# Feed-forward stage: PSUM banks of the up products, row sums moved to the vector engine, the final down pass, and an earlier prelude prefetch

A Trainium2 kernel in Tile, reviewed for correctness before it was run.

## The reference

~~~python
import jax
import jax.numpy as jnp
from jax import lax
import numpy as np
D_MODEL = 1024
BATCH = 1
SEQ = 2048
DEPTH = 1
CTX_LEN = 256
GRID_W = 64
RET_HEADS = 4
RET_DK = 128
RET_DV = 128
RET_CHUNK = 128
RET_W = RET_HEADS * RET_DV
RET_SCALE = RET_DK ** -0.5
ATT_HEADS = 8
ATT_KV_HEADS = 2
ATT_GROUP = ATT_HEADS // ATT_KV_HEADS
ATT_HD = 64
ATT_W = ATT_HEADS * ATT_HD
ATT_SCALE = ATT_HD ** -0.5
Q_BLOCK = 128
MIX_W = RET_W + ATT_W
D_FF = 4 * D_MODEL
ROPE_BASE = 10000.0
EPS = 1e-6
RQ_OFF = 0
RK_OFF = RQ_OFF + RET_HEADS * RET_DK
RV_OFF = RK_OFF + RET_HEADS * RET_DK
RG_OFF = RV_OFF + RET_W
AQ_OFF = RG_OFF + RET_W
AK_OFF = AQ_OFF + ATT_W
AV_OFF = AK_OFF + ATT_KV_HEADS * ATT_HD
D_IN = AV_OFF + ATT_KV_HEADS * ATT_HD
SPLIT_IDX = [RK_OFF, RV_OFF, RG_OFF, AQ_OFF, AK_OFF, AV_OFF]
kernel_name = "hybrid_retention_gqa_dit_layer"
def _rmsnorm(x, g):
    xf = x.astype(jnp.float32)
    y = xf * lax.rsqrt(jnp.mean(xf * xf, axis=-1, keepdims=True) + EPS)
    return (y * g.astype(jnp.float32)).astype(x.dtype)
def _modulate(h, shift, scale):
    return h * (1 + scale) + shift
def _freqs(n_pairs):
    return ROPE_BASE ** (-jnp.arange(n_pairs, dtype=jnp.float32) / n_pairs)
def _apply_rope(x, cos, sin):
    x1, x2 = jnp.split(x, 2, axis=-1)
    return jnp.concatenate([x1 * cos - x2 * sin, x1 * sin + x2 * cos], axis=-1).astype(x.dtype)
def _heads(t, n_heads):
    B, L, W = t.shape
    return t.reshape(B, L, n_heads, W // n_heads).transpose(0, 2, 1, 3)
def _retention_chunkwise(q, k, v, log_gamma, s0):
    B, H, L, dk = q.shape
    dv = v.shape[-1]
    n_chunks = L // RET_CHUNK
    def chunks(t):
        return jnp.moveaxis(t.reshape(B, H, n_chunks, RET_CHUNK, t.shape[-1]), 2, 0)
    idx = jnp.arange(RET_CHUNK, dtype=jnp.float32)
    lg = log_gamma.astype(jnp.float32)[:, None]
    rel = idx[:, None] - idx[None, :]
    intra = jnp.where(rel >= 0, jnp.exp(lg[:, :, None] * jnp.maximum(rel, 0.0)), 0.0)
    q_dec = jnp.exp(lg * (idx + 1.0))[:, :, None]
    k_dec = jnp.exp(lg * (RET_CHUNK - 1.0 - idx))[:, :, None]
    c_dec = jnp.exp(lg * RET_CHUNK)[:, :, None]
    def step(state, qkv):
        qf, kf, vf = (t.astype(jnp.float32) for t in qkv)
        scores = jnp.einsum('bhid,bhjd->bhij', qf, kf) * intra
        o = (jnp.einsum('bhij,bhjv->bhiv', scores, vf)
             + jnp.einsum('bhid,bhdv->bhiv', qf, state) * q_dec)
        state = state * c_dec + jnp.einsum('bhjd,bhjv->bhdv', kf * k_dec, vf)
        return state, o
    s_fin, o = lax.scan(step, s0, (chunks(q), chunks(k), chunks(v)))
    o = jnp.moveaxis(o, 0, 2).reshape(B, H, L, dv)
    return o, s_fin
def _retention_final_state(k, v, log_gamma):
    L = k.shape[2]
    pos = jnp.arange(L, dtype=jnp.float32)
    w = jnp.exp(log_gamma.astype(jnp.float32)[:, None] * (L - 1.0 - pos))
    return jnp.einsum('bhld,bhlv->bhdv', k.astype(jnp.float32) * w[:, :, None], v.astype(jnp.float32))
def _flip(t):
    return jnp.flip(t, axis=2)
def _bidir_retention(q, k, v, log_gamma, s0_fwd, s0_bwd):
    o_f, s_f = _retention_chunkwise(q, k, v, log_gamma[0], s0_fwd)
    o_b, s_b = _retention_chunkwise(_flip(q), _flip(k), _flip(v), log_gamma[1], s0_bwd)
    return o_f + _flip(o_b), s_f, s_b
def _ret_out(o, gate, gn_g):
    B, H, L, dv = o.shape
    mu = jnp.mean(o, axis=-1, keepdims=True)
    var = jnp.mean(jnp.square(o - mu), axis=-1, keepdims=True)
    o = ((o - mu) * lax.rsqrt(var + EPS)).transpose(0, 2, 1, 3).reshape(B, L, H * dv)
    o = o * gn_g.astype(jnp.float32)
    return (o * jax.nn.silu(gate.astype(jnp.float32))).astype(gate.dtype)
def _dense_attention(q, k, v):
    s = jnp.einsum('bqkgd,bskd->bkgqs', q, k).astype(jnp.float32) * ATT_SCALE
    p = jax.nn.softmax(s, axis=-1).astype(v.dtype)
    return jnp.einsum('bkgqs,bskd->bqkgd', p, v)
def _latent_attention(q, k_lat, v_lat, k_ctx, v_ctx):
    B, L = q.shape[:2]
    k_all = jnp.concatenate([k_ctx, k_lat], axis=1)
    v_all = jnp.concatenate([v_ctx, v_lat], axis=1)
    qb = jnp.moveaxis(q.reshape(B, L // Q_BLOCK, Q_BLOCK, ATT_KV_HEADS, ATT_GROUP, ATT_HD), 1, 0)
    o = lax.map(lambda qblk: _dense_attention(qblk, k_all, v_all), qb)
    return jnp.moveaxis(o, 0, 1).reshape(B, L, ATT_W)
def _sqrelu_mlp(h, w1, w2):
    return jnp.square(jax.nn.relu(h @ w1)) @ w2
def _layer(x, xc, c_act, cc_act, w_mod, b_mod, norm1_g, norm2_g, w_in, w_out,
           ret_log_rate, ret_gn_g, q_norm_g, k_norm_g, w_ff1, w_ff2,
           ret_cs, att_cs, ctx_out):
    B, L, _ = x.shape
    Lc = xc.shape[1]
    mod = (c_act @ w_mod + b_mod)[:, None, :]
    mod_c = (cc_act @ w_mod + b_mod)[None, None, :]
    sh1, sc1, g1, sh2, sc2, g2 = jnp.split(mod, 6, axis=-1)
    csh1, csc1, cg1, csh2, csc2, cg2 = jnp.split(mod_c, 6, axis=-1)
    log_gamma = jnp.log1p(-jnp.exp(ret_log_rate.astype(jnp.float32)))
    h = _modulate(_rmsnorm(x, norm1_g), sh1, sc1)
    hc = _modulate(_rmsnorm(xc, norm1_g), csh1, csc1)
    rq, rk, rv, rg, aq, ak, av = jnp.split(h @ w_in, SPLIT_IDX, axis=-1)
    if ctx_out:
        crq, crk, crv, crg, caq, cak, cav = jnp.split(hc @ w_in, SPLIT_IDX, axis=-1)
    else:
        crk, crv = jnp.split(hc @ w_in[:, RK_OFF:RG_OFF], 2, axis=-1)
        cak, cav = jnp.split(hc @ w_in[:, AK_OFF:D_IN], 2, axis=-1)
    crk_h = _heads(crk, RET_HEADS) * RET_SCALE
    crv_h = _heads(crv, RET_HEADS)
    if ctx_out:
        zeros = jnp.zeros((B, RET_HEADS, RET_DK, RET_DV), jnp.float32)
        ret_c, s_f, s_b = _bidir_retention(_heads(crq, RET_HEADS), crk_h, crv_h, log_gamma, zeros, zeros)
    else:
        s_f = _retention_final_state(crk_h, crv_h, log_gamma[0])
        s_b = _retention_final_state(_flip(crk_h), _flip(crv_h), log_gamma[1])
    rq_h = _apply_rope(_heads(rq, RET_HEADS), *ret_cs)
    rk_h = _apply_rope(_heads(rk, RET_HEADS), *ret_cs) * RET_SCALE
    ret, _, _ = _bidir_retention(rq_h, rk_h, _heads(rv, RET_HEADS), log_gamma, s_f, s_b)
    ret = _ret_out(ret, rg, ret_gn_g)
    q = _apply_rope(_rmsnorm(aq.reshape(B, L, ATT_HEADS, ATT_HD), q_norm_g), *att_cs)
    k = _apply_rope(_rmsnorm(ak.reshape(B, L, ATT_KV_HEADS, ATT_HD), k_norm_g), *att_cs)
    v = av.reshape(B, L, ATT_KV_HEADS, ATT_HD)
    kc = _rmsnorm(cak.reshape(B, Lc, ATT_KV_HEADS, ATT_HD), k_norm_g)
    vc = cav.reshape(B, Lc, ATT_KV_HEADS, ATT_HD)
    att = _latent_attention(q.reshape(B, L, ATT_KV_HEADS, ATT_GROUP, ATT_HD), k, v, kc, vc)
    x = x + g1 * (jnp.concatenate([ret, att], axis=-1) @ w_out)
    h2 = _modulate(_rmsnorm(x, norm2_g), sh2, sc2)
    x = x + g2 * _sqrelu_mlp(h2, w_ff1, w_ff2)
    if ctx_out:
        ret_c = _ret_out(ret_c, crg, ret_gn_g)
        qc = _rmsnorm(caq.reshape(B, Lc, ATT_KV_HEADS, ATT_GROUP, ATT_HD), q_norm_g)
        att_c = _dense_attention(qc, kc, vc).reshape(B, Lc, ATT_W)
        xc = xc + cg1 * (jnp.concatenate([ret_c, att_c], axis=-1) @ w_out)
        hc2 = _modulate(_rmsnorm(xc, norm2_g), csh2, csc2)
        xc = xc + cg2 * _sqrelu_mlp(hc2, w_ff1, w_ff2)
    return x, xc
def setup_inputs(seed: int = 0) -> dict:
    key = jax.random.key(seed)
    ks = jax.random.split(key, 17)
    f32 = jnp.float32
    nrm = lambda k, shape, s: jax.random.normal(k, shape, f32) * s
    base_rate = -(5.0 + jnp.arange(RET_HEADS, dtype=f32)) * np.float32(np.log(2.0))
    return {
        "x": nrm(ks[0], (BATCH, SEQ, D_MODEL), 1.0),
        "c": nrm(ks[1], (BATCH, D_MODEL), 1.0),
        "ctx": nrm(ks[2], (BATCH, CTX_LEN, D_MODEL), 1.0),
        "c_ctx": nrm(ks[3], (D_MODEL,), 1.0),
        "w_mod": nrm(ks[4], (DEPTH, D_MODEL, 6 * D_MODEL), 0.01),
        "b_mod": nrm(ks[5], (DEPTH, 6 * D_MODEL), 0.02),
        "norm1_g": 1.0 + nrm(ks[6], (DEPTH, D_MODEL), 0.02),
        "norm2_g": 1.0 + nrm(ks[7], (DEPTH, D_MODEL), 0.02),
        "w_in": nrm(ks[8], (DEPTH, D_MODEL, D_IN), D_MODEL ** -0.5),
        "w_out": nrm(ks[9], (DEPTH, MIX_W, D_MODEL), MIX_W ** -0.5),
        "ret_log_rate": base_rate[None, None, :] + nrm(ks[10], (DEPTH, 2, RET_HEADS), 0.05),
        "ret_gn_g": 1.0 + nrm(ks[11], (DEPTH, RET_W), 0.02),
        "q_norm_g": 1.0 + nrm(ks[12], (DEPTH, ATT_HD), 0.02),
        "k_norm_g": 1.0 + nrm(ks[13], (DEPTH, ATT_HD), 0.02),
        "w_ff1": nrm(ks[14], (DEPTH, D_MODEL, D_FF), D_MODEL ** -0.5),
        "w_ff2": nrm(ks[15], (DEPTH, D_FF, D_MODEL), D_FF ** -0.5),
        "final_norm_g": 1.0 + nrm(ks[16], (D_MODEL,), 0.02),
    }
def reference(x, c, ctx, c_ctx, w_mod, b_mod, norm1_g, norm2_g, w_in, w_out,
              ret_log_rate, ret_gn_g, q_norm_g, k_norm_g, w_ff1, w_ff2, final_norm_g):
    L = x.shape[1]
    ROWS = L // GRID_W
    t = jnp.arange(L, dtype=jnp.float32)
    ret_ang = t[:, None] * _freqs(RET_DK // 2)
    ret_cs = (jnp.cos(ret_ang), jnp.sin(ret_ang))
    row = jnp.repeat(jnp.arange(ROWS, dtype=jnp.float32), GRID_W)
    col = jnp.tile(jnp.arange(GRID_W, dtype=jnp.float32), ROWS)
    af = _freqs(ATT_HD // 4)
    att_ang = jnp.concatenate([row[:, None] * af, col[:, None] * af], axis=-1)[:, None, :]
    att_cs = (jnp.cos(att_ang), jnp.sin(att_ang))
    c_act = jax.nn.silu(c)
    cc_act = jax.nn.silu(c_ctx)
    xc = ctx
    for l in range(DEPTH):
        x, xc = _layer(x, xc, c_act, cc_act, w_mod[l], b_mod[l], norm1_g[l], norm2_g[l],
                       w_in[l], w_out[l], ret_log_rate[l], ret_gn_g[l], q_norm_g[l], k_norm_g[l],
                       w_ff1[l], w_ff2[l], ret_cs, att_cs, l < DEPTH - 1)
    return _rmsnorm(x, final_norm_g)
_drawn_inputs = setup_inputs
def setup_inputs(seed=0):
    import zlib
    import numpy as np
    out = dict(_drawn_inputs(seed))
    spreads = {}
    factors = {'ctx': 4.538,
     'c_ctx': 7.475,
     'norm1_g': 8.0,
     'norm2_g': 8.0,
     'ret_gn_g': 8.0,
     'q_norm_g': 8.0,
     'k_norm_g': 8.0,
     'final_norm_g': 2.86}
    for name, (base, spread) in spreads.items():
        noise = np.random.default_rng([zlib.crc32(name.encode()), seed]).standard_normal(out[name].shape)
        drawn = base * np.exp(spread * noise) if base else spread * noise
        out[name] = jnp.asarray(drawn.astype(out[name].dtype))
    for name, factor in factors.items():
        out[name] = (out[name] * factor).astype(out[name].dtype)
    return out
~~~

## The kernel before

This version passed the check below.

Parts that the change does not touch are left out, as marked.

~~~python
import math
from contextlib import ExitStack
import numpy as np
import concourse.bass as bass
import concourse.tile as tile
from concourse import mybir
from concourse._compat import with_exitstack
from concourse.masks import make_identity
F32 = mybir.dt.float32
F32R = mybir.dt.float32r
F16 = mybir.dt.float16
BF16 = mybir.dt.bfloat16
I32 = mybir.dt.int32
AF = mybir.ActivationFunctionType
ALU = mybir.AluOpType
AX = mybir.AxisListType
PSUM = bass.MemoryType.PSUM
DRAM = bass.MemoryType.DRAM
P = 128
D = 1024
KT = D // P
SEQ = 2048
CTX = 256
NT = SEQ // P
NC = CTX // P
NK = NT + NC
H = 4
CH = 128
HD = 64
DFF = 4096
EPS = 1e-6
RSC = 128.0 ** -0.5
PSHIFT = 8
EARLY = 1
ROW = 8192.0
VW = 2 * HD + 1
POOL_PAIRS = (0, 2, 4, 6, 7)
C_RQ, C_RK, C_RV, C_RG, C_AQ, C_AKV = 0, 512, 1024, 1536, 2048, 2560
# ... lines 39 to 43 left out
def layer_kernel(ctx: ExitStack, tc: tile.TileContext, a: dict, out: bass.AP):
    nc = tc.nc
    mm = nc.tensor.matmul
    const = ctx.enter_context(tc.tile_pool(name="const", bufs=1, reuse_waits="tile"))
    dram = ctx.enter_context(tc.tile_pool(name="dram", bufs=1, space=DRAM))
    ident = const.tile([P, P], F32, name="ident")
    make_identity(nc, ident)
    def split(hi, lo, src, eng=None):
        nc.scalar.activation(hi, src, AF.Copy)
        (eng or nc.vector).tensor_tensor(lo, src, f32(hi), op=ALU.subtract)
    def split16(hi, lo, src, eng=None):
        nc.scalar.activation(hi, src, AF.Copy)
        (eng or nc.vector).tensor_tensor(lo, src, hi, op=ALU.subtract)
    half = const.tile([P, 8], F32, name="half")
    nc.gpsimd.memset(half, -0.5)
    def rsqrt(pool, src, n, scale, tag):
        v, y = (pool.tile([P, 8], F32, name=f"r{x}_{tag}", tag=f"r{x}")[:, :n] for x in "vy")
# ... lines 61 to 63 left out
    def scratch(name, n, shape, dtype=F32):
        return [dram.tile(shape, dtype, name=f"{name}{i}", tag=f"{name}{i}") for i in range(n)]
# ... lines 66 to 71 left out
    av_d = dram.tile([P, 2, NK, HD], F32, name="av", tag="av")
    sf_d = scratch("sf", NT, [P, 512])
    vm_d = dram.tile([P], F32, name="vm", tag="vm")
    sm_d = dram.tile([P, 6], F32, name="smd", tag="smd")
    g1_d = [dram.tile([D], F32, name=f"g1d{i}", tag=f"g1d{i}") for i in range(2)]
# ... lines 77 to 80 left out
    gs_d = dram.tile([D], F32, name="gs", tag="gs")
    gate_d = [dram.tile([D], F32, name=f"gate{r}", tag=f"gate{r}") for r in range(2)]
    a1 = const.tile([P, 2, KT], F32, name="a1")
    s1 = const.tile([P, 2, KT], F32, name="s1")
    a2 = const.tile([P, KT], F32, name="a2")
    s2 = const.tile([P, KT], F32, name="s2")
    wmx = const.tile([P, 88], F32, name="wmx")
    sc1 = const.tile([P, 1], F32, name="sc1")
    scu = const.tile([P, 1], F32, name="scu")
    sc2 = const.tile([P, 1], F32, name="sc2")
    gns = const.tile([P, 2], F32, name="gns")
    sco = const.tile([P, 1], F32, name="sco")
# ... lines 93 to 96 left out
    kp = keep.enter_context(tc.tile_pool(name="kp", bufs=1, reuse_waits="tile"))
    ks = kp.tile([P, 2, NK * P], F16, name="ks")
    wv = kp.tile([P, 2, NK, VW + 1], F16, name="wv")
    inv = kp.tile([P, 1], F32, name="inv")
    dT, tf, tb = (kp.tile([P, 4, P], F32, name=n) for n in ("dT", "tf", "tb"))
    kd = kp.tile([P, 2, 4], F32, name="kd")
    cd = kp.tile([P, 2, 4], F32, name="cd")
    class Group:
# ... lines 105 to 107 left out
        def load(self, pool=None, tag="qr", bufs=4):
            self.qr = (pool or qp).tile([P, 2, 4, P], F16, name="qr", tag=tag, bufs=bufs)
# ... lines 110 to 114 left out
        def minima(self, pool):
            tag = f"nm{self.n}" if self.n < EARLY else "nm"
            self.nm = pool.tile([P, 2, 2, 5], F32, name="nm", tag=tag)
        def piece(self, i, pool=None, tag="mp"):
            m = self.m[i] = (pool or psS).tile([P, 512], F32, name="mp", tag=tag)
# ... lines 120 to 140 left out
        def turn(self):
            self.m = psS.tile([P, 4, P], F32, name="mp", tag="mp")
# ... lines 143 to 149 left out
        def scores(self, kt):
            ps = self.s[kt] = psS.tile([P, 512], F32, name="st", tag="st")
# ... lines 152 to 155 left out
        def exp(self, kt):
            if kt % 2 == 0:
                self.p[kt // 2] = pp.tile([P, 2, 512], F32, name="p32", tag="p32")
            nc.scalar.activation(self.p[kt // 2][:, kt % 2], self.s.pop(kt), AF.Exp, scale=HD**-0.5)
        def cast(self, j):
            hi = self.hi[j] = pp.tile([P, 2, 512], F16, name="phi", tag="phi")
            nc.scalar.activation(hi, self.p[j], AF.Copy)
        def low(self, j, i=None):
            if i in (None, 0):
                self.lo[j] = pp.tile([P, 2, 512], F16, name="plo", tag="plo")
# ... lines 166 to 170 left out
        def values(self, j):
            if j == 0:
                self.o = [psV.tile([P, 2, VW], F32, name=f"o{b}", tag=f"o{b}") for b in range(2)]
# ... lines 174 to 184 left out
        def evacuate(self):
            self.so = op.tile([P, 4, VW], F32, name="so", tag="so")
            nc.scalar.activation(self.so[:, :2], self.o[0], AF.Copy)
            nc.scalar.activation(self.so[:, 2:], self.o[1], AF.Copy)
        def invert(self):
            self.r = sm.tile([P, 4], F32, name="r", tag="r")
# ... lines 191 to 200 left out
    with ExitStack() as st:
        xp = st.enter_context(tc.tile_pool(name="xp", bufs=4, reuse_waits="tile"))
        tp = st.enter_context(tc.tile_pool(name="tp", bufs=4, reuse_waits="tile"))
        hp = st.enter_context(tc.tile_pool(name="hp", bufs=1, reuse_waits="tile"))
        wp = st.enter_context(tc.tile_pool(name="wp", bufs=6, reuse_waits="tile"))
        sg = st.enter_context(tc.tile_pool(name="sg", bufs=2, reuse_waits="tile"))
        op = st.enter_context(tc.tile_pool(name="op", bufs=2, reuse_waits="tile"))
        sm = st.enter_context(tc.tile_pool(name="sm", bufs=3, reuse_waits="tile"))
        one = st.enter_context(tc.tile_pool(name="one", bufs=1, reuse_waits="tile"))
        psM = st.enter_context(tc.tile_pool(name="psM", bufs=2, space=PSUM, reuse_waits="tile"))
        psT = st.enter_context(tc.tile_pool(name="psT", bufs=2, space=PSUM, reuse_waits="tile"))
        psO = st.enter_context(tc.tile_pool(name="psO", bufs=3, space=PSUM, reuse_waits="tile"))
        st.enter_context(tc.manual_schedule())
        ORDER = [C_RV, C_RK, C_AKV, C_AQ, C_RG, C_RQ]
        TILES = [("c", i) for i in range(NC)] + [("l", i) for i in range(NT)]
# ... lines 216 to 221 left out
        STEPS = ("dma", "mm", "turn", "copy", "work", "mix", "extra", "store")
# ... lines 223 to 225 left out
        cc = one.tile([P, KT, 2], F32, name="cc")
        cst = one.tile([P, KT, 2, 16], F32, name="cst", tag="macc")
        ones = one.tile([P, 32], F32, name="ones")
        n1 = one.tile([P, KT], F32, name="n1")
        n2 = one.tile([P, KT], F32, name="n2")
        g2 = one.tile([P, 2, 2, HD], F32, name="g2")
        gnb = one.tile([P, 512], F32, name="gnb")
        bk = one.tile([P, KT], F32, name="bk")
        lgp = one.tile([P, 10], F32, name="lgp")
        def columns(b, n):
            ps = psT.tile([P, 4, P], F32, name="psx", tag="psx")
# ... lines 237 to 240 left out
        class Modulation:
            W = 2 * P
# ... lines 243 to 245 left out
            def load(self, k):
                n = 2 + self.q * 4 + k // 2
                self.w[k] = hp.tile([P, 2, 2, self.W], F32, name=f"wm{n}", tag=f"h{n}")
# ... lines 249 to 252 left out
            def product(self, k):
                if k == 0:
                    self.ps = psM.tile([P, 512], F32, name="mpm", tag="mp")
# ... lines 256 to 264 left out
            def shift_and_scale(self):
                f = slice(2 * self.q, 2 * self.q + 2)
                scale = sm.tile([P, 2, 2], F32, name="sc", tag="sc")
# ... lines 268 to 273 left out
                m, b = sm.tile([P, 2, 2], F32, name="hb", tag="hb"), bk[:, f]
# ... lines 275 to 283 left out
        def later_rows(j, use, qs):
            x = {}
            def load(i, k):
                w = x[i, k] = sg.tile([P, 2, 512], F32, name="wmr", tag="wmr")
                src = a["w_mod"][0, k * P : (k + 2) * P, (j + i) * 512 : (j + i + 1) * 512]
                nc.sync.dma_start(w, src.rearrange("(k p) n -> p k n", p=P))
            def add(i, k):
                w = x.pop((i, k))
                if k == 0:
                    x["acc"] = one.tile([P, 512], F32, name="macc", tag="macc")
# ... lines 294 to 299 left out
            def sums(i):
                if i == 0:
                    x["ps"] = psM.tile([P, 512], F32, name="mps", tag="mps", bufs=1)
                mm(x["ps"][32 * i : 32 * i + 32], ones, x["acc"], start=True, stop=True)
            def biases():
                b = x["b"] = op.tile([P, 512], F32, name="mrow", tag="xs", bufs=3)
# ... lines 306 to 338 left out
        def load_x(m):
            kind, i = TILES[m]
            x = xs[m] = xp.tile([P, D], F32, name=f"x_{kind}{i}", tag="x")
            src = a["ctx"] if kind == "c" else a["x"]
            nc.sync.dma_start(x, src[0, i * P : (i + 1) * P, :])
        def squares(m):
            xs["ss", m] = ss = sm.tile([P, 1], F32, name="ss", tag="ss")
            junk = tp.tile([P, D], BF16, name="junk", tag="junk", bufs=1)
# ... lines 347 to 352 left out
        def turn_h(m, p):
            if p == 0:
                hs[m] = hp.tile([P, 2, KT, P], F16, name=f"h{m}", tag=f"h{m}")
            ps = ts[m, p] = psT.tile([P, 4, P], F32, name="psx", tag="psx")
            for j in range(4):
                nc.tensor.transpose(ps[:, j], xs[m][:, (4 * p + j) * P : (4 * p + j + 1) * P], ident)
        def modulate(m, p):
            c, f = (1 if TILES[m][0] == "c" else 0), slice(4 * p, 4 * p + 4)
            t = tp.tile([P, 4, P], F32, name="t", tag="t")
# ... lines 362 to 384 left out
        class Weights:
            def __init__(self, col, width):
                self.col, self.width, self.raw, self.parts = col, width, {}, {}
            def fetch(self, k):
                if k == 0:
                    self.sums = sm.tile([P, KT], F32, name="ws", tag="ws", bufs=2)
                w = self.raw[k] = sg.tile([P, 2, 512], F32, name="wst", tag="wst", bufs=4)
                src = a["w_in"][0, k * P : (k + 2) * P, self.col : self.col + self.width]
                nc.sync.dma_start(w[:, :, : self.width], src.rearrange("(k p) n -> p k n", p=P))
            def bound(self, k):
                for r in range(2):
                    junk = tp.tile([P, D], BF16, name="junk", tag="junk", bufs=1)
                    to = self.sums[:, k + r : k + r + 1]
                    nc.scalar.activation(junk[:, : self.width], self.raw[k][:, r, : self.width], AF.Abs, accum_out=to)
            def greatest(self):
                m = self.m = sm.tile([P, KT + 2], F32, name="wm8", tag="wm8", bufs=2)
                e = m[:, KT : KT + 1]
                self.x = one.tile([P, P], F32, name="wmb", tag="wmb")
# ... lines 403 to 405 left out
            def spread(self):
                self.ps = psT.tile([P, 4, P], F32, name="psx", tag="psx")[:, 0]
# ... lines 408 to 416 left out
            def split(self, k):
                hi = wp.tile([P, 2, 512], F16, name="whi", tag="whi")
                lo = wp.tile([P, 2, 512], F16, name="wlo", tag="wlo")
# ... lines 420 to 439 left out
        def balance(g):
            m = sm.tile([P, 4], F32, name="gm", tag="gm", bufs=1)
# ... lines 442 to 453 left out
        class Row:
# ... lines 455 to 507 left out
            def products(self, half):
                if half == 0:
                    self.ps = psO.tile([P, 512], F32, name="pso", tag="pso")
# ... lines 511 to 517 left out
            def evacuate(self):
                self.x = op.tile([P, 512], F32, name="xs", tag="xs", bufs=3)[:, : self.w.width]
# ... lines 520 to 524 left out
            def table(self, src, d):
                self.tb = op.tile([P, 2, d], F32, name=f"tb{d}", tag=f"tb{d}")
# ... lines 527 to 529 left out
            def rope(self, h, d):
                x = self.x[:, : h * d].rearrange("p (h d) -> p h d", h=h)
                if h == 2:
                    self.kn = op.tile([P, 2, 2, HD], F32, name="kn", tag="kn")
# ... lines 534 to 537 left out
                    t1, t2 = (op.tile([P, 2, HD], F32, name=n, tag=n) for n in ("k1", "k2"))
                else:
                    t1, t2 = (tp.tile([P, 512], F32, name=n, tag="t") for n in ("t1", "t2"))
# ... lines 541 to 547 left out
            def rope_add(self):
# ... lines 549 to 554 left out
                self.y = op.tile([P, 512], F32, name="ys", tag="ys")
                y = self.y.rearrange("p (h d) -> p h d", h=t1.shape[1])
                nc.vector.tensor_tensor(y, t1, t2, op=ALU.add)
            def turn(self):
                self.pt = psT.tile([P, 4, P], F32, name="psx", tag="psx")
                for h in range(4):
                    nc.tensor.transpose(self.pt[:, h], self.y[:, h * P : (h + 1) * P], ident)
            def turned(self):
                self.z = op.tile([P, 512], F32, name="zs", tag="zs")
# ... lines 564 to 566 left out
            def gate(self):
                self.y = op.tile([P, 512], F32, name="ys", tag="ys")
# ... lines 569 to 572 left out
            def head_squares(self, h):
                self.sq = tp.tile([P, 512], F32, name="sq", tag="t")[:, : h * HD]
                nc.scalar.activation(self.sq, self.x[:, : h * HD], AF.Square)
            def head_sums(self, h):
                self.ss = sm.tile([P, h], F32, name=f"hs{h}", tag=f"hs{h}")
# ... lines 578 to 585 left out
            def split_turned(self):
                self.z = op.tile([P, 2, 4, P], F16, name="qhl", tag="zs")
# ... lines 588 to 591 left out
            def high_key(self):
                kh = op.tile([P, 2, HD], F16, name="kh", tag="kh", bufs=1)
                nc.scalar.activation(kh, self.y, AF.Copy)
                nc.vector.tensor_tensor(self.kn[:, :, 1], self.y, kh, op=ALU.subtract)
            def turn_key(self):
                self.pt = psT.tile([P, 4, P], F32, name="psx", tag="psx")
# ... lines 598 to 603 left out
        def value_parts(q0):
            x = {}
            def load():
                nc.vector.memset(wv[:, :, :, HD : HD + 1], 1.0)
                for i in range(3):
                    x[i] = xp.tile([P, 2, 6, HD], F32, name="vn", tag="x")
                    nc.sync.dma_start(x[i], av_d[:, :, 6 * i : 6 * i + 6])
                w = xp.tile([P, P + 8], F32, name="vma", tag="x")
# ... lines 612 to 621 left out
            def read():
                nc.sync.dma_start(x["m"], vm_d.partition_broadcast(P))
            def scale():
                e = x["e"]
                nc.vector.tensor_reduce(e, x["m"], axis=AX.X, op=ALU.max)
# ... lines 627 to 643 left out
        def maxima(i, q):
            x = {}
            def load():
                w = x[0] = sg.tile([P, D], F32, name="wm", tag="wm")
# ... lines 648 to 654 left out
            def greatest():
# ... lines 656 to 658 left out
                else:
                    junk = tp.tile([P, D], BF16, name="junk", tag="junk", bufs=1)
# ... lines 661 to 663 left out
        def ff_scales(q0):
            x = {}
            def load():
                w = x["w"] = xp.tile([P, D], F32, name="fs", tag="x")
                x["m"] = w[:, 6:774]
                for i in range(2):
                    x["g", i] = xp.tile([P, D], F32, name="fg", tag="x")
# ... lines 671 to 684 left out
            def scales():
                b = x["b"] = sm.tile([P, 16], F32, name="fsb", tag="fsb", bufs=1)
# ... lines 687 to 732 left out
            def output_gate(i):
                b = x["b"]
                h = x["h", i] = xp.tile([P, D], F32, name="fh", tag="x")
# ... lines 736 to 750 left out
        def decay_tables(q0, q1):
            x = {}
            def load():
                x["rel"] = sg.tile([P, 4, P], F32, name="rel", tag="wm")
                nc.sync.dma_start(x["rel"], a["rel"])
                w = x["w"] = sg.tile([P, D], F32, name="dw", tag="wm")
# ... lines 757 to 804 left out
        def forward_states(c, q):
            x = {}
            def load():
                x["k"] = sg.tile([P, 2, 512], F32, name="rkv", tag="wm")
                for i, src in enumerate((rk_d, rv_d)):
                    nc.sync.dma_start(x["k"][:, i], src[c])
            def weigh():
                x["w"] = sg.tile([P, 4, P], F32, name="rkw", tag="wmr")
                k = x["k"][:, 0].rearrange("p (h d) -> p h d", h=4)
                nc.gpsimd.tensor_tensor(x["w"], k, bc(kd[:, 0].unsqueeze(2), [P, 4, P]), op=ALU.mult)
            def product():
                x["ps"] = psM.tile([P, 4, P], F32, name="mpr", tag="mps", bufs=1)
# ... lines 817 to 819 left out
            def update():
                old = states.get("s")
                s = states["s"] = sg.tile([P, 4, P], F32, name="rst", tag="wst", bufs=4)
# ... lines 823 to 835 left out
            if c > 0:
                at(q + 1, "store", store)
        def first_maxima(n, pool, tag, bufs, q_load, qs):
            g = groups[n]
            at(q_load, "dma", g.load, pool, tag, bufs)
# ... lines 841 to 865 left out
        rows = sg.tile([P, D], F32, name="rows", tag="wm")
# ... lines 867 to 931 left out
    def pool(stack, name, bufs=1, **kw):
        return stack.enter_context(tc.tile_pool(name=name, bufs=bufs, reuse_waits="tile", **kw))
# ... lines 934 to 943 left out
    ks2 = vp.tile([P, 2, NK * P], F16, name="ks2")
    unit = vp.tile([P, 1], F32, name="unit")
# ... lines 946 to 948 left out
    zeros = vp.tile([P, P], F16, name="zeros")
    nc.vector.memset(zeros, 0.0)
    mts = [vp.tile([P, 4, P], F32, name=f"mt{i}") for i in range(2)]
# ... lines 952 to 958 left out
    def bank(i, shape=(P, 4, P)):
        return psX.tile(list(shape), F32, name=f"bank{i}", tag=f"bank{i}")
# ... lines 961 to 973 left out
    def rsqrt_chain(src, n, scale, tag, chain=chain, eps=EPS):
        v, y = (sm.tile([P, n], F32, name=f"c{x}_{tag}", tag=f"c{x}_{tag}") for x in "vy")
# ... lines 976 to 978 left out
    LAG = 22
# ... lines 980 to 1015 left out
    BUFS = {"orv": 3, "ork": 2, "okw": 2, "oo": 2, "sb": 2, "ma": 2}
    wo = rp.tile([P, KT, 2, D], F16, name="wo")
    def room_tile(tag, dtype=F32, shape=(P, 512)):
        return rp.tile(list(shape), dtype, name=tag, tag=tag, bufs=BUFS.get(tag, 1))
    RF, R0 = 35, 66
    rets = {}
    def retention(k0):
# ... lines 1023 to 1068 left out
        def stats(c, hs):
            if 0 in hs:
                x["st", c] = sm.tile([P, 4, 6], F32, name="bn", tag="bn")
                x["mv", c] = sm.tile([P, 4, 2], F32, name="mv", tag="mv")
# ... lines 1073 to 1076 left out
        def root(c):
            mv = x["mv", c]
            r = x["r", c] = rsqrt_chain(mv[:, :, 1], 4, gns[:, 0:1], "gn", eps=gns[:, 1:2])
            mr = x["mr", c] = sm.tile([P, 4], F32, name="mr", tag="mr")
# ... lines 1081 to 1132 left out
    def output_weights(k0):
        w_ = {}
        def gates(i):
            g = w_["g", i] = xp.tile([P, D], F32, name="g1b", tag="hb", bufs=2)
            nc.sync.dma_start(g, g1_d[i].partition_broadcast(P))
        def fetch(k, n):
            w = xp.tile([P, 2, 512], F32, name="wos", tag="xr", bufs=3)
# ... lines 1140 to 1153 left out
        for i in range(2 * KT):
            k, n = i % KT, i // KT
            j = k0 + 4 + 4 * i
            if i % 2 == 0:
                on(k0 + 1 if i == 0 else j - 5, "dma", fetch, k, n)
            on(j, "late", gate, k, n)
            on(j + 1, "late", part, k, n, 0)
            on(j + 2, "late", part, k, n, 1)
    PLACES = (0, 1, 2, 3, 5, 6, 7, 8, 11, 12, 13, 14, 16, 17, 18, 19)
    def output_tile(t, k, last):
        y = {}
        def fetch_x():
            y["x"] = xp.tile([P, D], F32, name="xr", tag="xr", bufs=3)
# ... lines 1167 to 1172 left out
        def part(w, i):
# ... lines 1174 to 1176 left out
            else:
                nc.vector.tensor_tensor(y[w, 1], y["ps"], y[w, 0], op=ALU.subtract)
        def product(n, k):
            if k == 0:
# ... lines 1181 to 1191 left out
        def square(n):
            if n == 0:
                y["ss"] = sm.tile([P, 2], F32, name="ss", tag="ss")
            c = slice(n * 512, (n + 1) * 512)
            junk = xp.tile([P, 512], F32, name="junk", tag="u")
# ... lines 1197 to 1211 left out
        def modulate(q):
            s = slice(4 * q, 4 * q + 4)
            u = y["u", q] = xp.tile([P, 4, P], F32, name="u", tag="u")
            nc.vector.tensor_tensor(u, y["ps"], bc(a2[:, s].unsqueeze(2), [P, 4, P]), op=ALU.mult)
        def shift_(q):
            s = slice(4 * q, 4 * q + 4)
            u = y["u", q]
            nc.gpsimd.tensor_tensor(u, u, bc(s2[:, s].unsqueeze(2), [P, 4, P]), op=ALU.add)
        def store_h(q):
            nc.sync.dma_start(h2_d[t][:, 4 * q : 4 * q + 4], y["u", q])
# ... lines 1222 to 1227 left out
        on(k - 2, "dma", fetch_x)
        places = PLACES
        if last:
            places = (-6, -5, -4, -3, 0, 1, 2, 3, -1, -1, 0, 0, 4, 5, 6, 7)
        for j, at in enumerate(places):
            on(k + at, "pe", product, j // 8, j % 8)
        on(k + places[7] + 1 + (not last), "early", add, 0)
        on(k + places[7] + 2 + (not last), "cast", square, 0)
        made = k + places[15] + 1
        on(made, "early", add, 1)
        on(made, "cast", square, 1)
# ... lines 1239 to 1253 left out
    def difference(x, to, p, q, at=None):
        if at:
            x[to] = x[at]
        else:
            x[to] = xp.tile(list(x[p].shape), F32, name="hs", tag="hu", bufs=3)
        nc.gpsimd.tensor_tensor(x[to], x[p], x[q], op=ALU.subtract)
    def h_pair(hf, j):
        x = {}
        def fetch(g):
            w = xp.tile([P, KT, P], F32, name="hb", tag="hb", bufs=2)
# ... lines 1264 to 1267 left out
        def form(i, w):
            f = xp.tile([P, 2, 4, P], F16, name="hp", tag="hp", bufs=2)
# ... lines 1270 to 1295 left out
    FB = 256
    NF = FB // P
    NB = DFF // FB
    NM = NT // 2
    NS = NB // 2
    HALF = 512
    ff = {}
    early_ff = ctx.enter_context(ExitStack())
    late_ff = ctx.enter_context(ExitStack())
    def open_early():
        attn.close()
        keep.close()
        ff["h"] = pool(early_ff, "fh", 7)
        ff["w1"] = pool(early_ff, "fw", 7)
        ff["r"] = pool(early_ff, "fr")
        ff["ps1"] = pool(early_ff, "fp1", 4, space=PSUM)
    def open_late():
        room.close()
        ff["w2"] = pool(late_ff, "fw2", 4, side="right")
        ff["u"] = pool(late_ff, "fu", 2, side="right")
        ff["a"] = pool(late_ff, "fa", 8, side="right")
        ff["sm"] = pool(late_ff, "fsm", 2, side="right")
    raw1, w1, hs = {}, {}, {}
    def fetch_w1(b):
        f0 = b % NB * FB
        for i in range(2):
            w = xp.tile([P, D], F32, name="w1r", tag="xr", bufs=3).rearrange("p (k n) -> p k n", k=4)
# ... lines 1323 to 1326 left out
    def sum_w1(b, to, x, y, op):
        s = raw1[b, to] = xp.tile([P, 4, P], F32, name="w1s", tag="w1s", bufs=4)
        nc.gpsimd.tensor_tensor(s, raw1[b, x], raw1[b, y], op=op)
    SUMS1 = [("s1", "a21", "a22", ALU.add), ("s2", "s1", "a11", ALU.subtract)]
    SUMS1 += [("s3", "a11", "a21", ALU.subtract), ("s4", "a12", "s2", ALU.subtract)]
    UP = [("a11", 0, "A"), ("a12", 3, "B"), ("s2", 1, "A"), ("s1", 5, "C")]
    UP += [("s3", 2, "A"), ("a22", 4, "A"), ("s4", 6, "C")]
    def form_w1(b, n):
        w = w1[b, n] = ff["w1"].tile([P, 2, 4, P], F16, name="w1f", tag="w1f")
        src = raw1[b, UP[n][0]]
        nc.scalar.activation(w[:, 0], src, AF.Copy, scale=sc1)
        nc.vector.scalar_tensor_tensor(w[:, 1], src, sc1, w[:, 0], op0=ALU.mult, op1=ALU.subtract)
    def fetch_h(hf, n):
        h = hs[n] = ff["h"].tile([P, 2, 4, HALF], F16, name="hf", tag="hf")
        nc.sync.dma_start(h, hf_d[hf][UP[n][1]])
    pu, rs = {}, {}
    def up_part(b, n, k):
        c = UP[n][2]
        first = n in (0, 1, 3)
        if k == 0 and first:
            pu[c] = ff["ps1"].tile([P, HALF], F32, name="pu", tag="pu")
        whi, wlo = (w1[b, n][:, x, k] for x in range(2))
        hi, lo = (hs[n][:, x, k] for x in range(2))
        more = {"skip_group_check": not first}
        mm(pu[c], whi, hi, start=first and k == 0, stop=False, **more)
        mm(pu[c], whi, lo, start=False, stop=False, **more)
        mm(pu[c], wlo, hi, start=False, stop=k == 3, **more)
    def new_r(name):
        return ff["r"].tile([P, HALF], F32, name=name, tag="r", bufs=8)
    def up_out(b, n):
        x = rs.setdefault(b, {})
        ps = pu[UP[n][2]]
        def add(to, y):
            nc.vector.tensor_tensor(to, ps, y, op=ALU.add)
            return to
        def relu(r, src=None):
            nc.scalar.activation(r, r if src is None else src, AF.Relu, scale=scu)
            return r
        def copy(name):
            x[name] = new_r(name)
            nc.scalar.activation(x[name], ps, AF.Copy)
        if n == 0:
            copy("v")
        elif n == 1:
            x["a11"] = relu(add(x["v"], x["v"]))
        elif n == 2:
            copy("q")
        elif n == 3:
            x["c"] = ps
        elif n == 4:
            copy("w")
            nc.vector.tensor_tensor(x["w"], x["c"], x["w"], op=ALU.add)
            x["a22"] = relu(x["w"])
        elif n == 5:
            x["a12"] = relu(new_r("r"), ps)
        elif n == 6:
            x["a21"] = relu(add(x["q"], x["q"]))
    def square_r(b, w):
        r = rs[b][w]
        nc.scalar.activation(r, r, AF.Square)
    def sum_r(b, to, x, y, op, at=None):
        r = rs[b]
        r[to] = r[at] if at else new_r(to)
        nc.gpsimd.tensor_tensor(r[to], r[x], r[y], op=op)
    us = {}
    def split_r(b, w):
        u = ff["u"].tile([P, 2, HALF], F16, name=f"u{w}", tag=f"u{w}", bufs=3 if w in ("a22", "s3") else 2)
        split16(u[:, 0], u[:, 1], rs[b][w])
        us[b, w] = u
    at_unit = {}
    def at(g, fn, *args, first=False):
        at_unit.setdefault((max(g, 4), first), []).append((fn, args))
    def now(g, first):
        for fn, args in at_unit.pop((g, first), ()):
            fn(*args)
    def rows_of(b, g):
        at(g + 2, square_r, b, "a11")
        at(g + 3, split_r, b, "a11")
        at(g + 5, square_r, b, "a22")
        at(g + 6, split_r, b, "a22")
        at(g + 6, square_r, b, "a12")
        at(g + 7, split_r, b, "a12")
        at(g + 7, square_r, b, "a21")
        at(g + 7, sum_r, b, "s1", "a21", "a22", ALU.add)
        at(g + 7, sum_r, b, "s3", "a11", "a21", ALU.subtract, "a21")
        at(g + 8, sum_r, b, "s2", "s1", "a11", ALU.subtract, "a11")
        at(g + 8, sum_r, b, "s4", "a12", "s2", ALU.subtract, "a12")
        at(g + 8, split_r, b, "s1", first=True)
        at(g + 9, split_r, b, "s2", first=True)
        at(g + 9, split_r, b, "s3")
        at(g + 10, split_r, b, "s4", first=True)
    DOWN = [("a11", "b11", "A", "u"), ("a12", "b21", "A", (0, 0)), ("s2", "t2", "B", "u")]
    DOWN += [("s1", "t1", "C", (4, 1)), ("s4", "b22", "C", (0, 1)), ("s3", "t3", "D", (4, 1)), ("a22", "t4", "D", (4, 0))]
    W2 = [w for _, w, _, _ in DOWN]
    stored = set()
    def w2_job(b, load, do):
        x, forms = {}, []
        def fetch(i):
            w = xp.tile([P, D], F32, name="w2r", tag="hb", bufs=2)
            nc.sync.dma_start(w, a["w_ff2"][0, b * FB + i * P : b * FB + (i + 1) * P, :])
            x[i] = w
            x[f"b{i + 1}1"], x[f"b{i + 1}2"] = w[:, :HALF], w[:, HALF:]
        def gate(i):
            nc.gpsimd.tensor_tensor(x[i], x[i], g2b[0], op=ALU.mult)
        def form(w):
            tag = ("hp", "u")[len(forms) % 2]
            f = xp.tile([P, 2, HALF], F16, name="w2f", tag=tag, bufs=2)
# ... lines 1434 to 1451 left out
    def load_w2(s, n):
        assert all((b, W2[n]) in stored for b in (2 * (s % NS), 2 * (s % NS) + 1)), (s, n)
        w = w2[s, n] = ff["w2"].tile([P, 2, 2, HALF], F16, name="w2t", tag="w2t")
        nc.sync.dma_start(w, w2f_d[s % NS][n])
    accs, pd, sums = [None] * NM, {}, {}
    def down(s, n, m):
        ua, _, c, _ = DOWN[n]
        first = n in (0, 2, 3, 5)
        if first:
            pd[c, m] = ff["ps2"].tile([P, HALF], F32, name="pd", tag="pd")
        ps = pd[c, m]
        for j in range(2):
            uh, ul = (us[2 * s + j, ua][:, i, m * P : (m + 1) * P] for i in range(2))
            wh, wl = (w2[s, n][:, j, i] for i in range(2))
            more = {"skip_group_check": not first}
            mm(ps, uh, wh, start=first and j == 0, stop=False, **more)
            mm(ps, uh, wl, start=False, stop=False, **more)
            mm(ps, ul, wh, start=False, stop=j == 1, **more)
    def down_out(s, n, m):
        _, _, c, to = DOWN[n]
        ps = pd[c, m]
        if to == "u":
            if s % NS == 0 and n == 0:
                sums[m] = ff["a"].tile([P, HALF], F32, name="accu", tag="accu", bufs=4)
                nc.scalar.activation(sums[m], ps, AF.Copy, scale=sc2)
                return
            o = sums[m]
        else:
            o = accs[to[0] + m][:, to[1] * HALF : (to[1] + 1) * HALF]
        nc.vector.scalar_tensor_tensor(o, ps, sc2, o, op0=ALU.mult, op1=ALU.add)
    def add_sum(m, q, eng):
        o = accs[q[0] + m][:, q[1] * HALF : (q[1] + 1) * HALF]
        eng.tensor_tensor(o, o, sums[m], op=ALU.add)
    def load_acc(hf, m):
        accs[m] = ff["a"].tile([P, D], F32, name="acc", tag="acc")
        nc.sync.dma_start(accs[m], x1_d[halves[hf][m]])
    def square(m, ss, c=slice(0, D), i=0):
        junk = xp.tile([P, D], BF16, name="junk", tag="u", bufs=2)
# ... lines 1490 to 1496 left out
    def scaled(m, r, spread=False, c=slice(0, D)):
        o = accs[m][:, c]
        if spread:
            nc.scalar.activation(o, o, AF.Copy, scale=r[m])
            nc.gpsimd.tensor_tensor(o, o, ff["fg"][:, c], op=ALU.mult)
        else:
            nc.vector.scalar_tensor_tensor(o, o, r[m], ff["fg"][:, c], op0=ALU.mult, op1=ALU.mult)
    def leave(hf, m, c=slice(0, D)):
        t = halves[hf][m]
        nc.sync.dma_start(out[0, t * P : (t + 1) * P, c], accs[m][:, c])
    g2b = []
    def fetch_gate():
        g2b.append(xp.tile([P, D], F32, name="g2b", tag="g2b", bufs=1))
        nc.sync.dma_start(g2b[0], gs_d.partition_broadcast(P))
    def prelude(k0):
        on(k0 - 8, "dma", fetch_w1, 0)
        on(k0 - 2, "late", sum_w1, 0, *SUMS1[0])
        on(k0 - 1, "late", sum_w1, 0, *SUMS1[1])
        on(k0, "begin", open_early)
        for n in range(7):
            on(k0 + n // 2, "dma", fetch_h, 0, n)
            on(k0 + 2 + 2 * n, "late", form_w1, 0, n)
        on(k0, "late", sum_w1, 0, *SUMS1[2])
        on(k0 + 3, "late", sum_w1, 0, *SUMS1[3])
        on(k0 + 16, "dma", fetch_w1, 1)
        on(k0 + 4, "dma", fetch_gate)
        places = (6, 16, 20, 24, 27, 30, 31)
        w2_job(
            0,
            lambda k, fn, *args: on(k0 + places[k], "dma", fn, *args),
            lambda k, fn, *args: on(k0 + places[k], "late", fn, *args),
        )
        for i in range(4):
            for k in range(4):
                on(k0 + 14 + 4 * i + k, "pe", up_part, 0, i, k)
            on(k0 + 17 + 4 * i, "late", up_out, 0, i)
            on(k0 + 24 + 2 * i, "late", sum_w1, 1, *SUMS1[i])
    on(made_at + 1, "begin", open_late)
    prelude(done)
    PHASES = ("begin", "scores", "piece", "maximum", "early", "exp", "cast", "low", "chain", "pe", "values")
    PHASES += ("late", "dma")
    with tc.manual_schedule():
        for k in range(min(events)[0], max(events)[0] + 1):
            for phase in PHASES:
                run(k, phase)
                if phase in ("maximum", "low", "late"):
                    link()
        assert not events and not chain
        NU = 14
        for b in range(2 * NB):
            g = 7 * b
            rows_of(b, g)
            if b + 1 < 2 * NB:
# ... lines 1550 to 1552 left out
                for n in range(7):
                    at(max(g + n + 1, 4 + n // 2), form_w1, b + 1, n, first=True)
            if b + 2 < 2 * NB:
                at(g + (3 if b else 5), fetch_w1, b + 2)
# ... lines 1557 to 1564 left out
        end_jobs = 4 + 5 * len(jobs) + 2
        for s in range(2 * NS):
            for n in range(7):
                at(NU * (s + 1) + 2 * n - 5, load_w2, s, n)
        for m in range(NM):
            at(NU - 6 + m // 2, load_acc, 0, m)
        for n in range(7):
            at(NU * NS - 7 + n, fetch_h, 1, n)
        ends = {}
        def fetch_final():
            ff["fg"] = xp.tile([P, D], F32, name="fgb", tag="hb", bufs=2)
            nc.sync.dma_start(ff["fg"], a["final_norm_g"].partition_broadcast(P))
        at(end_jobs, fetch_final)
        def begin_end(hf):
            ends["ss", hf] = ff["sm"].tile([P, 2 * NM], F32, name="ss", tag="ss")
# ... lines 1580 to 1585 left out
        def end_halves(hf, ms):
# ... lines 1587 to 1589 left out
            )
        g = NU * NS
        at(g, begin_end, 0)
        QUADS = [(0, 1), (4, 1), (4, 0)]
        for i, q in enumerate(QUADS):
            for m in range(4):
                at(g + 6 + i, add_sum, m, q, (nc.gpsimd, nc.vector)[m % 2])
        for lo, g0 in ((0, g + 9), (4, g + 13)):
            for m in range(lo, lo + 4):
# ... lines 1599 to 1605 left out
        for g in range(4, NU * 2 * NS):
            b, n = divmod(g, 7)
            s, u = divmod(g, NU)
            for k in range(4):
                up_part(b, n, k)
            up_out(b, n)
            if s == 0:
                now(g, True)
                now(g, False)
                rest_steps(1 if g > 5 else 0)
                if g == NU - 1:
                    rest_steps(len(rest))
                    banks.close()
                    ff["ps2"] = pool(late_ff, "fp2", 4, space=PSUM)
                continue
            ms = (0, 1) if u % 2 == 0 else (2, 3)
            down(s - 1, u // 2, ms[0])
            now(g, True)
            down_out(s - 1, u // 2, ms[0])
            down(s - 1, u // 2, ms[1])
            now(g, False)
            down_out(s - 1, u // 2, ms[1])
        s = 2 * NS - 1
        pairs = [(0, 0), (1, 0), (0, 1), (2, 0), (1, 1), (3, 0), (2, 1), (3, 1)]
        order = [(n, m) for n in range(3) for m in range(4)]
        order += [(3 + d, m) for m, d in pairs] + [(5 + d, m) for m, d in pairs]
        begin_end(1)
        lo, hi = slice(0, HALF), slice(HALF, D)
        steps = []
        for i, (n, m) in enumerate(order):
            if i % 2 == 0:
                now(NU * 2 * NS + i // 2, True)
                now(NU * 2 * NS + i // 2, False)
            down(s, n, m)
            down_out(s, n, m)
            if n == 2:
                for q, eng in zip(QUADS, (nc.vector, nc.gpsimd, nc.gpsimd)):
                    add_sum(m, q, eng)
            elif n == 4:
                end_square(1, m)
                if m == 3:
                    end_roots(1, range(4))
                    for j in range(4):
                        steps += [(end_scaled, j, j % 2 == 1), (leave, 1, j)]
            elif n == 5:
                end_square(1, 4 + m, hi)
            elif n == 6:
                end_square(1, 4 + m, lo, NM)
                if m == 1:
                    end_halves(1, (4, 5))
                    end_roots(1, (4, 5))
                    for j in (4, 5):
                        steps += [(end_scaled, j, j % 2 == 1), (leave, 1, j)]
                elif m > 1:
                    end_halves(1, (4 + m,))
                    end_roots(1, (4 + m,))
                    for c, spread in ((lo, False), (hi, True)):
                        steps += [(end_scaled, 4 + m, spread, c), (leave, 1, 4 + m, c)]
            for _ in range(2):
# ... lines 1665 to 1671 left out
def _constants():
    f = np.float32
    t = np.arange(SEQ, dtype=f)
    def freqs(n):
        return (np.float32(10000.0) ** (-np.arange(n, dtype=f) / f(n))).astype(f)
    ang = (t[:, None] * freqs(64)).astype(f)
    c, s = np.cos(ang).astype(f), np.sin(ang).astype(f)
    ret = np.stack([np.concatenate([c, c], 1), np.concatenate([-s, s], 1)], 1)
    row = np.repeat(np.arange(SEQ // 64, dtype=f), 64)
    col = np.tile(np.arange(64, dtype=f), SEQ // 64)
    af = freqs(16)
    ang = np.concatenate([row[:, None] * af, col[:, None] * af], 1).astype(f)
    c, s = np.cos(ang).astype(f), np.sin(ang).astype(f)
    att = np.stack([np.concatenate([c, c], 1), np.concatenate([-s, s], 1)], 1)
# ... lines 1686 to 1690 left out
def kernel(**inputs):
# ... lines 1692 to 1710 left out
    aps = {
        k: nc.dram_tensor(f"in_{k}", v.shape, mybir.dt.from_np(v.dtype), kind="ExternalInput").ap()
        for k, v in arrays.items()
    }
    out = nc.dram_tensor("out_0", (1, SEQ, D), F32, kind="ExternalOutput").ap()
    with tile.TileContext(nc, schedule_with_timeline_sim=True) as tc:
        layer_kernel(tc, aps, out)
    r = run_bass_kernel_spmd(nc, [{f"in_{k}": v for k, v in arrays.items()}], core_ids=[0])
    return r.results[0]["out_0"]
~~~

## The change

The change keeps two of the four up-projection quadrants (`a12`, `a21`) in PSUM after their relu, so they need no extra SBUF tile. The sums that read them move from GpSimd to the vector engine. The up banks become three rotating slots plus one for product B, and the last down pass borrows those banks so that U2 accumulates inside PSUM and the closing `add_sum` work moves into the last unit. The gate row and the first `w_ff2` job are fetched earlier.

~~~diff
--- before.py
+++ after.py
@@ -1307,9 +1307,9 @@
         keep.close()
         ff["h"] = pool(early_ff, "fh", 7)
         ff["w1"] = pool(early_ff, "fw", 7)
         ff["r"] = pool(early_ff, "fr")
-        ff["ps1"] = pool(early_ff, "fp1", 4, space=PSUM)
+        ff["ps1"] = pool(early_ff, "fp1", 3, space=PSUM)
     def open_late():
         room.close()
         ff["w2"] = pool(late_ff, "fw2", 4, side="right")
         ff["u"] = pool(late_ff, "fu", 2, side="right")
@@ -1339,13 +1339,15 @@
     def fetch_h(hf, n):
         h = hs[n] = ff["h"].tile([P, 2, 4, HALF], F16, name="hf", tag="hf")
         nc.sync.dma_start(h, hf_d[hf][UP[n][1]])
     pu, rs = {}, {}
+    def up_bank(c):
+        return ff["ps1"].tile([P, HALF], F32, name="pu", tag="pb" if c == "B" else "pu", bufs=1 if c == "B" else 3)
     def up_part(b, n, k):
         c = UP[n][2]
         first = n in (0, 1, 3)
         if k == 0 and first:
-            pu[c] = ff["ps1"].tile([P, HALF], F32, name="pu", tag="pu")
+            pu[c] = up_bank(c)
         whi, wlo = (w1[b, n][:, x, k] for x in range(2))
         hi, lo = (hs[n][:, x, k] for x in range(2))
         more = {"skip_group_check": not first}
         mm(pu[c], whi, hi, start=first and k == 0, stop=False, **more)
@@ -1358,10 +1360,10 @@
         ps = pu[UP[n][2]]
         def add(to, y):
             nc.vector.tensor_tensor(to, ps, y, op=ALU.add)
             return to
-        def relu(r, src=None):
-            nc.scalar.activation(r, r if src is None else src, AF.Relu, scale=scu)
+        def relu(r):
+            nc.scalar.activation(r, r, AF.Relu, scale=scu)
             return r
         def copy(name):
             x[name] = new_r(name)
             nc.scalar.activation(x[name], ps, AF.Copy)
@@ -1377,18 +1379,18 @@
             copy("w")
             nc.vector.tensor_tensor(x["w"], x["c"], x["w"], op=ALU.add)
             x["a22"] = relu(x["w"])
         elif n == 5:
-            x["a12"] = relu(new_r("r"), ps)
+            x["a12"] = relu(ps)
         elif n == 6:
-            x["a21"] = relu(add(x["q"], x["q"]))
+            x["a21"] = relu(add(ps, x["q"]))
     def square_r(b, w):
         r = rs[b][w]
         nc.scalar.activation(r, r, AF.Square)
     def sum_r(b, to, x, y, op, at=None):
         r = rs[b]
         r[to] = r[at] if at else new_r(to)
-        nc.gpsimd.tensor_tensor(r[to], r[x], r[y], op=op)
+        nc.vector.tensor_tensor(r[to], r[x], r[y], op=op)
     us = {}
     def split_r(b, w):
         u = ff["u"].tile([P, 2, HALF], F16, name=f"u{w}", tag=f"u{w}", bufs=3 if w in ("a22", "s3") else 2)
         split16(u[:, 0], u[:, 1], rs[b][w])
@@ -1405,14 +1407,14 @@
         at(g + 5, square_r, b, "a22")
         at(g + 6, split_r, b, "a22")
         at(g + 6, square_r, b, "a12")
         at(g + 7, split_r, b, "a12")
-        at(g + 7, square_r, b, "a21")
-        at(g + 7, sum_r, b, "s1", "a21", "a22", ALU.add)
-        at(g + 7, sum_r, b, "s3", "a11", "a21", ALU.subtract, "a21")
+        at(g + 7, square_r, b, "a21", first=True)
+        at(g + 8, sum_r, b, "s1", "a21", "a22", ALU.add, first=True)
+        at(g + 8, sum_r, b, "s3", "a11", "a21", ALU.subtract, "q", first=True)
         at(g + 8, sum_r, b, "s2", "s1", "a11", ALU.subtract, "a11")
-        at(g + 8, sum_r, b, "s4", "a12", "s2", ALU.subtract, "a12")
-        at(g + 8, split_r, b, "s1", first=True)
+        at(g + 8, split_r, b, "s1")
+        at(g + 9, sum_r, b, "s4", "a12", "s2", ALU.subtract, first=True)
         at(g + 9, split_r, b, "s2", first=True)
         at(g + 9, split_r, b, "s3")
         at(g + 10, split_r, b, "s4", first=True)
     DOWN = [("a11", "b11", "A", "u"), ("a12", "b21", "A", (0, 0)), ("s2", "t2", "B", "u")]
@@ -1453,12 +1455,17 @@
         assert all((b, W2[n]) in stored for b in (2 * (s % NS), 2 * (s % NS) + 1)), (s, n)
         w = w2[s, n] = ff["w2"].tile([P, 2, 2, HALF], F16, name="w2t", tag="w2t")
         nc.sync.dma_start(w, w2f_d[s % NS][n])
     accs, pd, sums = [None] * NM, {}, {}
+    LAST = [("A", (0, 0)), ("B", (0, 0)), ("A", (0, 1)), ("C", (4, 1)), ("C", (0, 1)), ("A", (4, 1)), ("A", (4, 0))]
     def down(s, n, m):
         ua, _, c, _ = DOWN[n]
         first = n in (0, 2, 3, 5)
-        if first:
+        if s == 2 * NS - 1:
+            c, first = LAST[n][0], n in (0, 1, 3)
+        if first and s == 2 * NS - 1 and c == "A":
+            pd[c, m] = up_bank("AAAB"[m])
+        elif first:
             pd[c, m] = ff["ps2"].tile([P, HALF], F32, name="pd", tag="pd")
         ps = pd[c, m]
         for j in range(2):
             uh, ul = (us[2 * s + j, ua][:, i, m * P : (m + 1) * P] for i in range(2))
@@ -1468,8 +1475,10 @@
             mm(ps, uh, wl, start=False, stop=False, **more)
             mm(ps, ul, wh, start=False, stop=j == 1, **more)
     def down_out(s, n, m):
         _, _, c, to = DOWN[n]
+        if s == 2 * NS - 1:
+            c, to = LAST[n]
         ps = pd[c, m]
         if to == "u":
             if s % NS == 0 and n == 0:
                 sums[m] = ff["a"].tile([P, HALF], F32, name="accu", tag="accu", bufs=4)
@@ -1518,10 +1527,10 @@
             on(k0 + 2 + 2 * n, "late", form_w1, 0, n)
         on(k0, "late", sum_w1, 0, *SUMS1[2])
         on(k0 + 3, "late", sum_w1, 0, *SUMS1[3])
         on(k0 + 16, "dma", fetch_w1, 1)
-        on(k0 + 4, "dma", fetch_gate)
-        places = (6, 16, 20, 24, 27, 30, 31)
+        on(k0 - 12, "dma", fetch_gate)
+        places = (-12, 8, 20, 24, 27, 30, 31)
         w2_job(
             0,
             lambda k, fn, *args: on(k0 + places[k], "dma", fn, *args),
             lambda k, fn, *args: on(k0 + places[k], "late", fn, *args),
@@ -1602,8 +1611,12 @@
                 k = g0 + 2 + (m % 4 + 1) // 2
                 at(k, end_scaled, m, m % 2 == 1)
                 at(k + 1, leave, 0, m)
                 at(k + 2, load_acc, 1, m)
+        g = NU * (2 * NS - 1)
+        for i, q in zip((10, 10, 12), ((0, 1), (4, 0), (4, 1))):
+            for m in range(4):
+                at(g + i + m // 2, add_sum, m, q, nc.gpsimd)
         for g in range(4, NU * 2 * NS):
             b, n = divmod(g, 7)
             s, u = divmod(g, NU)
             for k in range(4):
@@ -1637,12 +1650,9 @@
                 now(NU * 2 * NS + i // 2, True)
                 now(NU * 2 * NS + i // 2, False)
             down(s, n, m)
             down_out(s, n, m)
-            if n == 2:
-                for q, eng in zip(QUADS, (nc.vector, nc.gpsimd, nc.gpsimd)):
-                    add_sum(m, q, eng)
-            elif n == 4:
+            if n == 4:
                 end_square(1, m)
                 if m == 3:
                     end_roots(1, range(4))
                     for j in range(4):
~~~

## The check

The check is the build for the chip, then a run in the instruction-level simulator with its race detector on. The run must end, and the outputs must be finite and agree with the reference within bounds. The ways it can end:

A. it passes
B. a data race: two accesses to the same memory (SBUF, PSUM or DRAM) that nothing orders, a PSUM bank conflict among them
C. a semaphore race: a wait that different increments can meet, or an increment or clear that is not ordered with a wait and can change what the wait sees
D. deadlock or hang: instructions wait on each other for ever, whether the build finds the cycle, the simulator stops, or the run times out
E. NaN or inf turns up in an output or on the way
F. wrong values: finite, but they differ from the reference by more than the check allows
G. a read of memory that was never written or still holds another tile's data, or an access out of bounds
H. the build refuses the kernel: no space, an operand or instruction that the hardware rules do not allow, or a check of the builder such as low-precision accumulation
I. the chip stops the program with an error

## The review, before the run

**PSUM slots of tag `pu`, least trusted.** `up_bank` gives A and C `bufs=3` and B its own `pb`, so the total is still four banks.

A is now live until its last reader, `at(g + 9, sum_r, b, "s4", "a12", "s2", ...)`. C is live until `at(g + 8, sum_r, b, "s3", "a11", "a21", ...)`.

Steady state works. At g+7 the live tiles are A, C and the next A, which is three. C frees at g+8 and A at g+9, before the next C at g+10.

The tail is different. NU*2*NS = 14*16 = 224, and the last block b=31 has g=217. Its `s1` and `s3` sums fall at 225 and its `s4` sum at 226. The tail loop calls `now(224 + i // 2)` only for even i, so 225 runs at i=2 and 226 at i=4.

The order starts (0,0), (0,1), (0,2), (0,3), and n=0 takes `up_bank("AAAB"[m])`:
- i=0, m=0: A31 and C31 hold two slots, and m=0 takes the third. It keeps that slot until n=6, because A accumulates over n=0, 2, 5, 6.
- i=1, m=1: no slot is free. The next release is C31, which needs the `s3` sum written at i=2.
- i=2, m=2: the next release is A31, which needs `s4`, written at i=4.

The wait at i=1 closes on itself if the written order holds. `down_out(s, 0, 1)` is a `nc.vector.scalar_tensor_tensor` that reads the m=1 bank. It precedes the 225 sums, and `sum_r` is now also `nc.vector`. The matmul waits for C31, C31 waits for the vector `s3`, and `s3` stands behind a vector instruction that waits for the matmul.

Only reordering of the vector stream could break this, and the whole stage is inside `tc.manual_schedule()`. The rest of the code is tuned to written order. For example, the fourth `ua22` split at u=13 lands just after the `down` that frees its slot. The old tail took n=0 banks from `ps2`, where four were free.

**Prelude.** `fetch_gate` and the first `w2_job` step move to k0-12. If that step is the raw fetch, it holds both `hb` slots while `h_pair` may still need them. The hidden lines do not settle this. It is a second place where slots could run out.

**Engine rules, safe.** The PSUM page says GpSimd cannot touch PSUM and that a vector instruction may take only one tensor input from it. `s1`, `s3` and `s4` each read one PSUM and one SBUF operand. The in-place relu, square and add write fp32. GpSimd keeps only SBUF work (`add_sum` on `accs` and `sums`).

**Row algebra, safe.** `s3` goes into `q`, which is dead once `add(ps, x["q"])` has run. `s3` reads `a11` before `s2` overwrites it, and `s4` reads `s2` afterwards. Tag `r` still takes five tiles per block, at most seven live out of eight.

**Accumulation, safe.** `first` is n in (0, 1, 3) in the last pass, so A, B and C each start once. ScalarE and VectorE write A or C only after that bank's last matmul.

**Last-pass sums, safe.** (0,0) gets P1+P2, (0,1) gets U2+P5+P3, (4,1) gets P5+U2+P7, and (4,0) gets U2+P7+P4. The older `sums` are final at u=5 of the last unit and are added at u=10 to 13. Each of the three quadrants is added once.

**B and `ps2`, safe.** B31 is released at 218, so m=3 finds `pb` free. In the tail, `ps2` holds four B tiles, then four C tiles, each released in written order.

**Races, safe.** All tiles go through pools, so accesses to shared banks are ordered by tracked dependencies.

Chances: A 0.22, B 0.02, C 0.01, D 0.68, E 0.01, F 0.02, G 0.01, H 0.03, I 0.00.
Forecast: D.

## The result

The version deadlocked.

~~~text
DeadlockException: Deadlock detected!
Tile w2t_30548 (needed by I-30549, InstDMACopy from kernel.py::1457) is waiting for a slot of tag 'w2t' (without tag= or offset=, a tile's tag is its name) of pool 'fw2' (bufs=4); all of that tag's slots are held by w2t_30329, w2t_30402, w2t_30470, w2t_30503.
Tile pu_30488 (needed by I-30489, InstMatmult from kernel.py::1474) is waiting for a slot of tag 'pu' (without tag= or offset=, a tile's tag is its name) of pool 'fp1' (bufs=3); all of that tag's slots are held by pu_30217, pu_30332, pu_30480.
If the tiles on a line above must be live at the same time, raise bufs= for their tag or give some of them another tag.
  line 1726, in kernel: with tile.TileContext(nc, schedule_with_timeline_sim=True) as tc:
~~~

## The repair

A later version passed the same check. Against the failing version:

~~~diff
--- before.py
+++ after.py
@@ -1634,27 +1634,26 @@
             ms = (0, 1) if u % 2 == 0 else (2, 3)
             down(s - 1, u // 2, ms[0])
             now(g, True)
             down_out(s - 1, u // 2, ms[0])
             down(s - 1, u // 2, ms[1])
             now(g, False)
             down_out(s - 1, u // 2, ms[1])
         s = 2 * NS - 1
         pairs = [(0, 0), (1, 0), (0, 1), (2, 0), (1, 1), (3, 0), (2, 1), (3, 1)]
-        order = [(n, m) for n in range(3) for m in range(4)]
+        order = [(n, m) for n in (1, 0, 2) for m in range(4)]
         order += [(3 + d, m) for m, d in pairs] + [(5 + d, m) for m, d in pairs]
         begin_end(1)
         lo, hi = slice(0, HALF), slice(HALF, D)
         steps = []
         for i, (n, m) in enumerate(order):
-            if i % 2 == 0:
-                now(NU * 2 * NS + i // 2, True)
-                now(NU * 2 * NS + i // 2, False)
+            for first in (True, False):
+                now(NU * 2 * NS + i, first)
             down(s, n, m)
             down_out(s, n, m)
             if n == 4:
                 end_square(1, m)
                 if m == 3:
                     end_roots(1, range(4))
                     for j in range(4):
                         steps += [(end_scaled, j, j % 2 == 1), (leave, 1, j)]
             elif n == 5:
~~~

## Which parts matter

Each of these was run through the same check:

- only the part of the repair at lines 1643 to 1643 (from `order = [(n, m) for n in range(3) for m in range(4)]`) of the failing version: passed the check
- only the part of the repair at lines 1649 to 1651 (from `if i % 2 == 0:`) of the failing version: passed the check

## Why

The fault is a lack of `pu` slots in the closing down pass. Three lines, together with the longer lives of A and C, cause it: `up_bank`, which gives A and C `bufs=3`; `pd[c, m] = up_bank("AAAB"[m])`; and the tail's `if i % 2 == 0:` around `now(...)`.

The last block is b=31, with g = 7 * 31 = 217, and NU * 2 * NS = 224. After the change its A tile holds `a12` until the `s4` sum at g + 9 = 226. Its C tile holds `a21` until the `s1` and `s3` sums at g + 8 = 225. The tail runs `now(224 + i // 2)` on even i only, so 225 runs at i=2 and 226 at i=4.

The order begins with n=0. In code order:
- i=0: m=0 takes the third slot. It keeps that slot to n=6, since A accumulates over n = 0, 2, 5, 6.
- i=1: m=1 asks for a fourth slot.
- i=2: the sums that release C of block 31 are written.

The numbers in the message fit. Take `pu_30480` as m=0's tile. Six matmuls and one `down_out` follow, so m=1's tile is `pu_30488`, its first matmul is I-30489 and its `down_out` is I-30495. At i=2 the `s1` tile and sum follow (30496, 30497), and then `s3` (30498). The `s2` sum and the `s1` split take 30499 to 30502, and the next `load_w2` tile is `w2t_30503`, a number the message prints.

The circle is as follows. I-30489 waits for a slot. The next slot to free is C of block 31, after `s3`. `s3` is on `nc.vector`, written behind I-30495, also on `nc.vector`. I-30495 reads what I-30489 and its companions write.

The `w2t` line follows from this. Loads of s=15 sit at 219 + 2n, so n = 0 to 3 fill the four slots. The n=4 load at 227 waits for the n=0 tile, whose last reader is `down(15, 0, 3)` at i=3, behind the stuck matmul. `w2t_30503` holds its slot although it is written after I-30489. The DMA queue therefore ran ahead while the tensor stream stood.

Had m=1 passed, m=2 would have met the same circle with A of block 31: `s4` is written at i=4, behind m=2's own `down_out`.

Each part of the repair passed alone, so either is enough.
- `for n in (1, 0, 2)` puts product B, which uses `ps2`, at i=0 to 3. The first `pu` request comes at i=4, after `now(226)`, and m=1 and m=2 ask at i=5 and 6. Every releasing sum is then written before the request that needs its slot.
- `now(NU * 2 * NS + i, first)` runs unit 225 before m=1 and the `s4` sum of unit 226 before m=2.

Both are cures: they place the release ahead of the request. Accumulation is untouched, since A still starts at n=0 and B has only n=1.

The repair leaves alone the earlier prelude fetches, the `sums` additions and the reuse of `q`, and they pass with it. Moving `sum_r` to the vector engine completes the circle, but `s1`, `s3` and `s4` now read PSUM, which GpSimd cannot do, so going back is no remedy for them.

The message lists only slot waits. The vector stream's place is inferred from the written order under `tc.manual_schedule()` and from the count.

## On a chip

The build stops, so no program reaches a chip. If the same order were emitted with the same waits, the tensor and vector engines would wait on each other for ever; this rests on the code's order and on the Trainium skill's "Debugging Trainium Hangs", which lists unsatisfiable waits as a cause of hangs.

## The review in hindsight

The review named the fault and the letter. The deciding step was leaving the steady state and counting the tail separately: "225 runs at i=2 and 226 at i=4", set against a request at i=1. It then checked that the releasing sum and the blocked `down_out` share an engine: "C31 waits for the vector `s3`, and `s3` stands behind a vector instruction that waits for the matmul." Without that engine check, a release written after the request shows no more than a possible delay.

It also listed the late release that m=2 would have met. It did not follow the stall into `load_w2`, whose n=4 load at 227 waits on the n=0 tile; that line of the message is a consequence, so the verdict did not depend on it. Its second suspicion, the prelude's `hb` slots, did not come true: the repaired version keeps those places and passes.

## What to carry to other kernels

When a change lengthens a tile's life or cuts its tag's slots, count the live tiles in the epilogue as well as in the steady loop, because the epilogue may run its releases at a different pace. For each request that finds the tag full, find the instruction that frees the next slot and see whether it is written before or after the request. If it is written after, behind an instruction of the same engine that needs the requester's result, the streams keep the written order, and no other slot of the tag can come free, the wait closes on itself. Either running the releases sooner or putting work on other banks first can cure it, as both did here.
